# A change to a kernel

A Trainium2 kernel in Tile. Each change is traced through the code before it is run; then its result is given, and at the end why.

## The inputs

From the reference program:

~~~python
D_MODEL = 1024
BATCH = 1
SEQ = 256
DEPTH = 2
N_A_LAYERS = DEPTH // 2
N_B_LAYERS = DEPTH - N_A_LAYERS
MLSTM_HEADS = 4
MLSTM_INNER = 2 * D_MODEL
MLSTM_HEAD_DIM = MLSTM_INNER // MLSTM_HEADS
CONV_WIDTH = 4
MLSTM_CHUNK = 128
ATTN_HEADS = 16
ATTN_HEAD_DIM = D_MODEL // ATTN_HEADS
MOBA_BLOCK = 256
MOBA_TOPK = 3
MOBA_QCHUNK = 32
N_EXPERTS = 16
N_GROUPS = 4
EXPERTS_PER_GROUP = N_EXPERTS // N_GROUPS
MOE_TOPK = 2
D_FF_EXPERT = 512
MOE_ROW_BLOCK = 256
DEEPNORM_ALPHA = (2.0 * DEPTH) ** 0.25
DEEPNORM_BETA = (8.0 * DEPTH) ** -0.25
LN_EPS = 1e-5
N_MOD_PER_LAYER = 6
kernel_name = 'hybrid_mlstm_moba_groupmoe'
~~~

The reference program's inputs, by name, type and shape:

~~~text
x: float32 [1, 256, 1024]
c: float32 [1, 1024]
w_ada: float32 [1024, 14336]
b_ada: float32 [14336]
ln_g: float32 [2, 2, 1024]
ln_b: float32 [2, 2, 1024]
a_w_in: float32 [1, 1024, 4096]
a_conv_w: float32 [1, 4, 2048]
a_conv_b: float32 [1, 2048]
a_wq: float32 [1, 4, 512, 512]
a_wk: float32 [1, 4, 512, 512]
a_wv: float32 [1, 4, 512, 512]
a_w_if: float32 [1, 2048, 8]
a_b_if: float32 [1, 8]
a_gn_g: float32 [1, 2048]
a_skip: float32 [1, 2048]
a_w_out: float32 [1, 2048, 1024]
b_w_kv: float32 [1024, 2048]
b_wq: float32 [1, 1024, 1024]
b_wo: float32 [1, 1024, 1024]
moe_w_router: float32 [1024, 16]
moe_b_router: float32 [16]
moe_w_gate: float32 [2, 16, 1024, 512]
moe_w_up: float32 [2, 16, 1024, 512]
moe_w_down: float32 [2, 16, 512, 1024]
~~~

## The kernel

This version passes the check below. Parts that the changes do not touch are left out, as marked.

~~~python
from collections import deque
from contextlib import ExitStack
import numpy as np
import concourse.bass as bass
import concourse.tile as tile
from concourse import mybir
F32 = mybir.dt.float32
F32R = mybir.dt.float32r
BF16 = mybir.dt.bfloat16
I32 = mybir.dt.int32
AF = mybir.ActivationFunctionType
OP = mybir.AluOpType
AX = mybir.AxisListType
PSUM = bass.MemoryType.PSUM
P = 128
D = 1024
S = 256
NT = S // P
KD = D // P
DI = 2048
KI = DI // P
NH = 4
DH = DI // NH
AH = 16
E = 16
NG = 4
F = 512
SLOTS = 64
ALPHA = (2.0 * 2) ** 0.25
EPS = 1e-5
RING = 10
RING2 = 7
RATE = (1.0, 1.2, 1.2)
ON_PE = ()
AHEAD = 100
POOL_LO = 2
QZ = 3
BACC = dict(dynamic_dma_scratch_size=1024)
BIG = 1e30
PC = {}
_o = 0
for _n, _w in (("c", KD), ("bada", 112), ("lng", 32), ("lnb", 32), ("cb", KI), ("gn", KI), ("skip", KI),
               ("cw", 4 * KI), ("wif", KI * 8), ("wr", KD * E), ("bif", 2), ("br", E)):
    PC[_n] = (_o, _w)
    _o += _w
NPC = _o
CS = {}
_o = 0
for _n, _w in (("ident", P), ("hide", S), ("dist", 384), ("before", P), ("iota", SLOTS), ("idx", E), ("sel4", 32), ("self", 12), ("selr", E)):
    CS[_n] = (_o, _w)
    _o += _w
NCS = _o
def constants():
    a = np.zeros((P, NCS), np.float32)
    p = np.arange(P)[:, None]
    f = np.arange(P)[None, :]
    def put(name, v):
        o, w = CS[name]
        a[:, o:o + w] = v
    put("ident", np.eye(P))
    tri = np.where(p <= f, 0.0, BIG)
    put("hide", np.concatenate([tri, np.zeros((P, P))], 1))
    dd = (p - f).astype(np.float64)
    put("dist", np.concatenate([np.where(dd >= 0, dd, BIG), dd + P, np.where(dd >= 0, dd, BIG)], 1))
    put("before", (p < f))
    put("iota", np.arange(SLOTS)[None, :])
    put("idx", np.arange(E)[None, :])
    put("sel4", (p % 32 == 0))
    m = np.zeros((P, 12))
    for g in range(4):
        for j in range(4):
            m[32 * g + j, j] = 1
            m[32 * g + 4 + j, 4 + j] = 1
    put("self", m)
    m = np.zeros((P, E))
    for g in range(4):
        for j in range(E):
            m[32 * g + j, j] = 1
    put("selr", m)
    return a
def body(tc, **aps):
    with ExitStack() as ctx:
        _body(ctx, tc, **aps)
def _body(ctx, tc, x, w_ada, a_w_in, a_wq, a_wk, a_wv, a_w_out, b_w_kv, b_wq, b_wo, moe_w_gate, moe_w_up,
          moe_w_down, pc, rows, cst, out):
    nc = tc.nc
    V, A, G, T = nc.vector, nc.scalar, nc.gpsimd, nc.tensor
    keep = ctx.enter_context(tc.tile_pool(name="keep", bufs=1))
    small = ctx.enter_context(tc.tile_pool(name="small", bufs=2))
    ring = ctx.enter_context(tc.tile_pool(name="ring", bufs=RING))
    psA = ctx.enter_context(tc.tile_pool(name="psA", bufs=4, space=PSUM))
    psB = ctx.enter_context(tc.tile_pool(name="psB", bufs=4, space=PSUM))
    def bankA(name):
        return psA.tile([P, 512], F32, tag="A", name=name)
    def bankB(name):
        return psB.tile([P, 512], F32, tag="B", name=name)
    cs = keep.tile([P, NCS], F32, name="cs")
    pk = keep.tile([P, NPC], F32, name="pk")
    xt = keep.tile([P, NT, D], F32, name="xt")
    rw = keep.tile([P, P], F32, name="rw")
    G.memset(rw, 0.0)
    A.dma_start(pk[:, 0:KD], pc[:, 0:KD])
    A.dma_start(cs[:, 0:P], cst[:, 0:P])
    for q in range(4):
        A.dma_start(xt[:, :, 256 * q:256 * q + 256], x[:, 256 * q:256 * q + 256].rearrange("(t p) d -> p t d", p=P))
        if q == 0:
            A.dma_start(pk[:, KD:], pc[:, KD:])
    def C(name):
        o, w = CS[name]
        return cs[:, o:o + w]
    def K(name):
        o, w = PC[name]
        return pk[:, o:o + w]
    ident = C("ident")
    more = []
    work = []
    count = [0]
    def piece(name, src):
        count[0] += 1
        q = RING2 / (RING + RING2)
        pool = more[0] if more and int(count[0] * q) != int((count[0] - 1) * q) else ring
        t = pool.tile([P, 2048], F32, tag="w", name=name)
        v = t.rearrange("p (a b) -> p a b", b=src.shape[1])
        nc.sync.dma_start(v, src.rearrange("(k p) n -> p k n", p=P))
        return v
    def cols(w, j, name):
        v = [piece(f"{name}_{i}", w[512 * i:512 * i + 512, 512 * j:512 * j + 512]) for i in range(2)]
        return lambda k: v[k // 4][:, k % 4, :]
    turn = [0]
    def split(pool, src, name, n=512):
        hi = pool.tile([P, n], F32R, tag="whi", name=f"{name}h")
        lo = pool.tile([P, n], F32R, tag="wlo", name=f"{name}l")
        turn[0] += 1
        A.copy(hi, src)
        (G if turn[0] % POOL_LO == 0 else V).tensor_tensor(lo, src, hi.bitcast(F32), op=OP.subtract)
        return hi, lo
    def split_at(tile_, src):
        A.copy(tile_[:, 0, :], src)
        V.tensor_tensor(tile_[:, 1, :], src, tile_[:, 0, :].bitcast(F32), op=OP.subtract)
        return tile_[:, 0, :], tile_[:, 1, :]
    def split_to(hi, lo, src):
        A.copy(hi, src)
        V.tensor_tensor(lo, src, hi.bitcast(F32), op=OP.subtract)
    def mm3(ps, l, r, start, stop):
        T.matmul(ps, l[0], r[0], start=start, stop=False, skip_group_check=True)
        T.matmul(ps, l[0], r[1], start=False, stop=False, skip_group_check=True)
        T.matmul(ps, l[1], r[0], start=False, stop=stop, skip_group_check=True)
    def dense_cm(pool, w, ks, act, banks, name, part=None):
        for i, k in enumerate(ks):
            if part is not None and i not in part:
                continue
            pump()
            with tc.high_priority(AHEAD):
                hi, lo = split(pool, w(k), f"{name}{k}")
            h, l = act(i)
            for c in range(4):
                o = banks[c // 2][:, 256 * (c % 2):256 * (c % 2) + 256]
                mm3(o, (hi[:, P * c:P * c + P], lo[:, P * c:P * c + P]), (h, l), i == 0 and c % 2 == 0, i == len(ks) - 1)
    def dense_tm(pool, w, ks, act, banks, name):
        for i, k in enumerate(ks):
            pump()
            with tc.high_priority(AHEAD):
                wp = split(pool, w(k), f"{name}{k}")
            for t in range(NT):
                mm3(banks[t], act(i, t), wp, i == 0, i == len(ks) - 1)
    mod = keep.tile([P, 14, KD], F32, name="mod")
    coef = keep.tile([P, 8, KD], F32, name="coef")
    csil = keep.tile([P, KD], F32, name="csil")
    epsc = keep.tile([P, 1], F32, name="epsc")
    ones = keep.tile([P, 32], F32, name="ones")
# ... lines 171 to 174 left out
    before = keep.tile([P, P], BF16, name="before")
    onesq = keep.tile([P, P], BF16, name="onesq")
    G.memset(onesq, 1.0)
    def is_gate(j):
        return j < 12 and j % 3 == 2
    def ada_columns(j, hf, mr):
        pt = bankB(f"adat{j}_{hf}")
        q = slice(64 * hf, 64 * hf + 64)
        for b in range(2):
            T.transpose(pt[:, 64 * b:64 * b + 64], mr[q, P * b:P * b + P], ident[q, q])
        k = 4 * hf
        V.tensor_tensor(mod[:, j, k:k + 4].rearrange("p (g b) -> p b g", b=2),
                        pt[:, 0:P].rearrange("p (b g z) -> p b g z", b=2, g=2)[:, :, :, 0],
                        K("bada")[:, 8 * j + k:8 * j + k + 4].rearrange("p (g b) -> p b g", b=2), op=OP.add)
    def ada_load(j, hf, i):
        return piece(f"ada{j}_{hf}_{i}", w_ada[512 * i:512 * i + 512, D * j + 512 * hf:D * j + 512 * hf + 512])
    def ada_sum(j, hf, red, accs):
# ... lines 192 to 200 left out
        if not is_gate(j):
            mr = small.tile([P, 256], F32, tag="cv", name=f"mr{j}_{hf}")
        elif hf == 0:
            mr = gaterow[j] = keep.tile([P, 256], F32, tag=f"mr{j % 2}", name=f"mr{j}")
# ... lines 205 to 209 left out
    def ada_columns(j, hf, mr):
        pt = bankB(f"adat{j}_{hf}")
        q = slice(64 * hf, 64 * hf + 64)
        for b in range(2):
            T.transpose(pt[:, 64 * b:64 * b + 64], mr[q, P * b:P * b + P], ident[q, q])
        k = 4 * hf
        V.tensor_tensor(mod[:, j, k:k + 4].rearrange("p (g b) -> p b g", b=2),
                        pt[:, 0:P].rearrange("p (b g z) -> p b g z", b=2, g=2)[:, :, :, 0],
                        K("bada")[:, 8 * j + k:8 * j + k + 4].rearrange("p (g b) -> p b g", b=2), op=OP.add)
    def ada_end(j, hf, red, accs, delay):
        mr = ada_sum(j, hf, red, accs)
        for _ in range(delay):
            yield 0
        if not is_gate(j):
            ada_columns(j, hf, mr)
    def ada_steps(j, hf, nacc=1, delay=8):
        acc = [work[0].tile([P, 512], F32, tag="adacc", name=f"adacc{j}_{hf}_{i}") for i in range(nacc)]
# ... lines 227 to 237 left out
        for _ in range(delay):
            yield 0
        yield from ada_end(j, hf, ones, acc, delay // 4)
    def ada_pe(j, hf, delay=2):
# ... lines 242 to 247 left out
        pr = work[0].tile([P, 512], F32, tag="adacc", name=f"adapr{j}_{hf}")
        A.copy(pr, ps)
        yield 8
        for _ in range(delay):
            yield 0
        yield from ada_end(j, hf, C("sel4"), [pr], delay)
    def run_all(g):
        for _ in g:
            pass
# ... lines 257 to 259 left out
    def step(g):
        try:
            return next(g)
        except StopIteration:
            return None
    def pump():
        for g in list(tail):
            if step(g) is None:
                tail.remove(g)
        rate[1] = min(rate[1] + rate[0], 4.0)
        while todo and rate[1] >= 1:
            r = step(todo[0])
            if r:
                rate[1] -= r
            else:
                tail.append(todo.popleft())
    def ada_all():
        for q in (tail, todo):
            while q:
                run_all(q.popleft())
    def queue(js, r):
        rate[0] = r
        todo.extend((ada_pe if j in ON_PE else ada_steps)(j, hf) for j in js for hf in range(2))
    def gate_rows(j):
        gt = keep.tile([P, D], F32, tag="gate", name=f"gate{j}")
        for h in range(2):
            pg = bankB(f"adag{j}_{h}")
            for g in range(2):
                q = 2 * h + g
                T.matmul(pg[:, 256 * g:256 * g + 256], ident[:, 32 * q:32 * q + 1].to_broadcast([P, P]), gaterow[j],
                         start=True, stop=True)
            A.activation(gt[:, 512 * h:512 * h + 512], pg, AF.Identity, bias=ones[:, 0:1])
        return gt
    def coefs(i, ln, jsh, ks=slice(0, KD)):
        sc = coef[:, 2 * i, :]
        sh = coef[:, 2 * i + 1, :]
        V.tensor_scalar(sc[:, ks], mod[:, jsh + 1, ks], 1.0, None, op0=OP.add)
        if ln is None:
            V.tensor_copy(sh[:, ks], mod[:, jsh, ks])
        else:
            V.tensor_tensor(sh, sc, K("lnb")[:, 8 * ln:8 * ln + 8], op=OP.mult)
            V.tensor_tensor(sh, sh, mod[:, jsh, :], op=OP.add)
            V.tensor_tensor(sc, sc, K("lng")[:, 8 * ln:8 * ln + 8], op=OP.mult)
        return sc, sh
    def ln_rows(ln, pool, tag, scale):
        t = pool.tile([P, 2, D], F32, tag=tag, name=f"lnrow{ln}")
        for q in range(2):
            for h in range(2):
                pg = bankB(f"lnps{ln}_{q}_{h}")
                for z in range(4):
                    r = 32 * q + 8 * ln + 4 * h + z
                    T.matmul(pg[:, P * z:P * z + P], ident[:, r:r + 1].to_broadcast([P, P]), rw, start=True, stop=True)
                A.activation(t[:, q, 512 * h:512 * h + 512], pg, AF.Copy, scale=scale)
        return t
    def modulated(src, emit, name, k2s=range(KD // 2)):
        for k2 in k2s:
            pt = bankB(f"{name}{k2}")
            for kk in range(2):
                k = 2 * k2 + kk
                for t in range(NT):
                    T.transpose(pt[:, 256 * kk + P * t:256 * kk + P * t + P], src[:, t, P * k:P * k + P], ident)
            for kk in range(2):
                emit(2 * k2 + kk, pt[:, 256 * kk:256 * kk + 256], k2 % 2)
    def affine(dst, ps, sc, sh, k, odd):
        if odd:
            V.tensor_scalar(dst, ps, sc[:, k:k + 1], sh[:, k:k + 1], op0=OP.mult, op1=OP.add)
        else:
            A.activation(dst, ps, AF.Identity, bias=sh[:, k:k + 1], scale=sc[:, k:k + 1])
    def affine_split(hi, lo, sc, sh, nm):
        def emit(k, ps, odd):
            t = small.tile([P, S], F32, tag="cv", name=f"{nm}{k}")
            affine(t, ps, sc, sh, k, odd)
            split_to(hi[:, k, :], lo[:, k, :], t)
        return emit
    def rstd_of(dst, var):
        A.activation(dst, var, AF.Sqrt, bias=epsc)
        V.reciprocal(dst, dst)
    def add_gated(t, h, y, gate, name):
        c = slice(512 * h, 512 * h + 512)
        tmp = small.tile([P, 512], F32, tag="lntmp", name=f"lntmp{name}{t}{h}")
        V.tensor_tensor(tmp, y, gate[:, c], op=OP.mult)
        V.tensor_tensor(xt[:, t, c], xt[:, t, c], tmp, op=OP.add)
    def ln_stats(t, y, gate, name):
        st = small.tile([P, 2, 6], F32, tag="lnst", name=f"lnst{name}{t}")
        mv = small.tile([P, 2], F32, tag="lnmv", name=f"lnmv{name}{t}")
        rs = small.tile([P, 1], F32, tag="lnrs", name=f"lnrs{name}{t}")
        for h in range(2):
            if y is not None:
                add_gated(t, h, y[h], gate, name)
            V.bn_stats(st[:, h, :], xt[:, t, 512 * h:512 * h + 512])
        V.bn_aggr(mv, st)
        rstd_of(rs, mv[:, 1:2])
        return mv[:, 0:1], rs
    def normalise(t, st, on_act=False):
        if on_act:
            nb = small.tile([P, 1], F32, tag="lnnb", name=f"lnnb{count[0]}_{t}")
            V.scalar_tensor_tensor(nb, st[0], -1.0, st[1], op0=OP.mult, op1=OP.mult)
            A.activation(xt[:, t, :], xt[:, t, :], AF.Identity, bias=nb, scale=st[1])
            return
        V.tensor_scalar(xt[:, t, :], xt[:, t, :], st[0], st[1], op0=OP.subtract, op1=OP.mult)
    def ln_affine(row):
        for t in range(NT):
            G.tensor_tensor(xt[:, t, :], xt[:, t, :], row[:, 0, :], op=OP.mult)
            G.tensor_tensor(xt[:, t, :], xt[:, t, :], row[:, 1, :], op=OP.add)
    actx = ExitStack()
    pa = actx.enter_context(tc.tile_pool(name="pa", bufs=1))
    work.append(actx.enter_context(tc.tile_pool(name="worka", bufs=2)))
    ph = pa.tile([P, KD, S], F32R, name="hh")
    pl_ = pa.tile([P, KD, S], F32R, name="hl")
    xc = pa.tile([P, KI, S], F32, name="xc")
    vall = pa.tile([P, NH, NT, DH], F32, tag="vall", name="vall")
    sT = pa.tile([P, NH, 384], F32, name="sT")
    wif = pa.tile([P, KI, 32], F32, name="wif")
    G.memset(wif, 0.0)
    G.tensor_copy(wif[:, :, 0:8], K("wif").rearrange("p (k j) -> p k j", j=8))
    wsp = actx.enter_context(tc.tile_pool(name="wsp", bufs=5))
    hide = C("hide")
    cw = K("cw").rearrange("p (j k) -> p j k", j=4)
    win = {}
    banks = [[(bankA, bankB)[h // 2](f"xm{h}_{i}") for i in range(2)] for h in range(3)]
    hact = lambda k: (ph[:, k, :], pl_[:, k, :])
    def xm_dense(h, w, banks, part):
        dense_cm(wsp, w, range(KD), hact, banks, f"win{h}_", part)
    sc, sh = coef[:, 0, :], mod[:, 0, :]
    def start_ada(q):
        ps = bankB(f"adas{q}")
        for m in (1, 0):
            w = piece(f"ada{m}_{q}", w_ada[:, D * m + 256 * q:D * m + 256 * q + 256])
            acc = work[0].tile([P, 2, 256], F32, tag="adacc", name=f"adacc{m}_{q}")
# ... lines 389 to 396 left out
        mr = small.tile([P, 256], F32, tag="cv", name=f"mrs{q}")
# ... lines 398 to 406 left out
    def start_loads(q):
# ... lines 408 to 415 left out
        if q == 1:
            A.dma_start(cs[:, P:], cst[:, P:])
            A.dma_start(rw[0:96, :], rows)
            G.tensor_copy(before, C("before"))
    def start_dense(q, hs=range(3)):
        for h in hs:
            xm_dense(h, lambda k: win[h, k], banks[h], range(2 * q, 2 * q + 2))
# ... lines 423 to 430 left out
    def xm_part(h, banks=None):
# ... lines 432 to 434 left out
        xm = pa.tile([P, 4, 3 + S], F32, tag="xm", name=f"xm{h}")
# ... lines 436 to 438 left out
        mh = pa.tile([P, 4, S], F32R, tag="mh", name=f"mh{h}")
        ml = pa.tile([P, 4, S], F32R, tag="ml", name=f"ml{h}")
        split_to(mh, ml, xm[:, :, 3:3 + S])
        cv = pa.tile([P, 4, S], F32, tag="q", name=f"cv{h}")
# ... lines 443 to 446 left out
                    V.tensor_scalar(cv[:, c, :], xm[:, c, 0:S], cw[:, 0, n:n + 1], K("cb")[:, n:n + 1], op0=OP.mult, op1=OP.add)
# ... lines 448 to 450 left out
        ch = pa.tile([P, 4, S], F32R, tag="ch", name=f"ch{h}")
        cl = pa.tile([P, 4, S], F32R, tag="cl", name=f"cl{h}")
        split_to(ch, cl, xc[:, 4 * h:4 * h + 4, :])
        return mh, ml, ch, cl
    def qkv_part(h, parts):
# ... lines 456 to 461 left out
        qT = pa.tile([P, 4, S], F32, tag="q", name=f"qT{h}")
        kT = pa.tile([P, 4, S], F32, tag="k", name=f"kT{h}")
# ... lines 464 to 475 left out
    def gates_part():
# ... lines 477 to 480 left out
        sif = pa.tile([P, S], F32, name="sif")
# ... lines 482 to 485 left out
        r1 = [small.tile([NH, 2, S], F32, tag="lntmp", name=f"grow{i}") for i in range(2)]
        gi, gf, ge, gu = [r1[i // 2][:, i % 2, :] for i in range(4)]
        gl, gd = [small.tile([NH, S], F32, tag="cv", name=f"growa{i}") for i in range(2)]
        gb, gz = [work[0].tile([NH, 384], F32, tag="arg", name=f"growb{i}")[:, 0:S] for i in range(2)]
        gg, gm = ge, gu
        V.tensor_scalar(gi, pg2[0:NH, 0:S], K("bif")[0:NH, 0:1], None, op0=OP.add)
        V.tensor_scalar(gf, pg2[0:NH, S:2 * S], K("bif")[0:NH, 1:2], None, op0=OP.add)
        V.scalar_tensor_tensor(ge, gf, -1.0, gf, op0=OP.mult, op1=OP.min)
        A.activation(ge, ge, AF.Exp)
        V.tensor_scalar(gu, ge, 1.0, None, op0=OP.add)
        A.activation(gl, gu, AF.Ln)
        V.tensor_scalar(gd, gu, -1.0, None, op0=OP.add)
        V.tensor_tensor(gd, ge, gd, op=OP.subtract)
        V.reciprocal(gu, gu)
        V.tensor_tensor(gd, gd, gu, op=OP.mult)
        V.tensor_tensor(gl, gl, gd, op=OP.add)
        V.scalar_tensor_tensor(gf, gf, 0.0, gl, op0=OP.min, op1=OP.subtract)
        G.memset(gz, 0.0)
        V.tensor_tensor_scan(gb, gf, gz, 0.0, op0=OP.add, op1=OP.add)
        V.tensor_tensor(gg, gi, gb, op=OP.subtract)
        gM = pa.tile([P, S], F32, name="gM")
# ... lines 507 to 509 left out
        A.activation(gm, gm, AF.Exp, scale=-1.0)
        pcol = bankB("pgcol")
        for t in range(NT):
            T.transpose(pcol[:, 8 * t:8 * t + 4], gg[:, P * t:P * t + P], ident[0:NH, 0:NH])
            T.transpose(pcol[:, 8 * t + 4:8 * t + 8], gm[:, P * t:P * t + P], ident[0:NH, 0:NH])
        gcol = pa.tile([P, NT, 8], F32, name="gcol")
        V.tensor_copy(gcol, pcol[:, 0:16].rearrange("p (t j) -> p t j", t=2))
        return gM, gcol
    def decay_part(h, gM, gcol):
        pm = bankB(f"pm{h}")
        T.matmul(pm[:, 0:S], ident[:, h:h + 1].to_broadcast([P, P]), gM, start=True, stop=True)
        arg = work[0].tile([P, 384], F32, tag="arg", name=f"arg{h}")
        V.scalar_tensor_tensor(arg[:, 0:S], pm[:, 0:S], gcol[:, 0, h:h + 1], hide, op0=OP.subtract, op1=OP.max)
        V.scalar_tensor_tensor(arg[:, S:384], pm[:, P:S], gcol[:, 1, h:h + 1], hide[:, 0:P], op0=OP.subtract, op1=OP.max)
        A.activation(arg, arg, AF.Exp, scale=-1.0)
        V.tensor_tensor(sT[:, h, :], sT[:, h, :], arg, op=OP.mult)
    start_dense(3, range(1))
# ... lines 527 to 536 left out
    def z_dense(h, part):
        if h not in zs:
            zs[h] = cols(a_w_in, 4 + h, f"wz{h}"), [(bankA if h < 2 else bankB)(f"z{h}_{i}") for i in range(2)]
        dense_cm(wsp, zs[h][0], range(KD), hact, zs[h][1], f"wz{h}_", part)
    def z_out(h):
        sz = pa.tile([P, 4, S], F32, tag=("q", "k")[h % 2], name=f"sz{h}")
        for i in range(2):
            A.activation(sz[:, 2 * i:2 * i + 2, :], zs[h][1][i].rearrange("p (a b) -> p a b", a=2), AF.Silu)
        return sz
    def z_part(h):
        z_dense(h, range(KD))
        return z_out(h)
# ... lines 549 to 556 left out
    dr = small.tile([P, S], F32, tag="cv", name="denrow")
# ... lines 558 to 561 left out
    den = pa.tile([P, NT, NH], F32, name="den")
    pdv = pdt[:, 0:S].rearrange("p (t h z) -> p t h z", t=NT, h=NH)[:, :, :, 0]
    V.scalar_tensor_tensor(den, pdv, -1.0, gcol[:, :, 4:8], op0=OP.mult, op1=OP.max)
    V.tensor_tensor(den, den, pdv, op=OP.max)
    V.reciprocal(den, den)
    den2 = pa.tile([P, NT, NH], F32, name="den2")
    V.tensor_tensor(den2, den, den, op=OP.mult)
    def num_part(h):
# ... lines 570 to 576 left out
        mv = small.tile([P, NT, 2], F32, tag="gnmv", name=f"gnmv{h}")
        for t in range(NT):
            st = small.tile([P, 6], F32, tag="gnst", name=f"gnst{h}_{t}")
            V.bn_stats(st, nums[t])
            V.bn_aggr(mv[:, t, :], st)
        sg = small.tile([P, NT], F32, tag="sg", name=f"sg{h}")
# ... lines 583 to 585 left out
        hn = pa.tile([P, NT, DH], F32, tag="ch", name=f"hn{h}")
        nb = small.tile([P, NT], F32, tag="gnnb", name=f"gnnb{h}")
# ... lines 588 to 591 left out
    def act_part(h, hn):
        ah = pa.tile([P, 4, S], F32R, tag=("mh", "cl")[h % 2], name=f"ah{h}")
        al = pa.tile([P, 4, S], F32R, tag=("ml", "xm")[h % 2], name=f"al{h}")
        for c2 in range(2):
# ... lines 596 to 600 left out
            for c in range(2):
                n = 4 * h + 2 * c2 + c
                u = small.tile([P, S], F32, tag="cv", name=f"u{n}")
                A.activation(u, pt[:, 256 * c:256 * c + 256], AF.Copy, scale=K("gn")[:, n:n + 1])
                V.scalar_tensor_tensor(u, xc[:, n, :], K("skip")[:, n:n + 1], u, op0=OP.mult, op1=OP.add)
# ... lines 606 to 608 left out
    def wout_load(h):
        return [piece(f"wout{h}_{hf}", a_w_out[512 * h:512 * h + 512, 512 * hf:512 * hf + 512]) for hf in range(2)]
    def wout_part(h, w, ahl):
        ws = {}
        late = pa.tile([P, 4, 2, 512], F32R, tag="vall", name="wlate") if h == 3 else None
# ... lines 614 to 638 left out
        gate = wout_part(h, w, ahl)
# ... lines 640 to 643 left out
    def moe(layer, y, gate1, last):
        ln0 = 2 * layer
        jm = 6 * layer + 3
        with ExitStack() as mc:
            more.append(mc.enter_context(tc.tile_pool(name=f"ring2{layer}", bufs=RING2)))
            mc.callback(more.clear)
            pm = mc.enter_context(tc.tile_pool(name=f"pm{layer}", bufs=1))
            p2 = mc.enter_context(tc.tile_pool(name=f"pmd{layer}", bufs=2))
            sc, sh = coefs(1, ln0, jm)
            wr = pm.tile([P, KD, 32], F32, name=f"wr{layer}")
            G.memset(wr, 0.0)
            wk = K("wr").rearrange("p (k e) -> p k e", e=E)
            V.tensor_tensor(wr[:, :, 0:E], wk, sc.unsqueeze(2).to_broadcast([P, KD, E]), op=OP.mult)
            pl = bankB(f"pl{layer}")
            for k in range(KD):
                T.matmul(pl[:, 0:NT * E].rearrange("p (t e) -> p t e", t=NT), sh[:, k:k + 1].to_broadcast([P, P]),
                         wk[:, k, :].unsqueeze(1).to_broadcast([P, NT, E]), start=(k == 0), stop=False, skip_group_check=True)
            xT = p2.tile([P, NT, KD, P], F32, tag="xe", name=f"xT{layer}")
            xh = pm.tile([P, NT, D], F32R, name=f"xh{layer}")
            xl = pm.tile([P, NT, D], F32R, name=f"xl{layer}")
            for t in range(NT):
# ... lines 665 to 675 left out
                lr = small.tile([P, P], F32, tag="cv", name=f"lr{layer}_{t}")
# ... lines 677 to 681 left out
            def sm(nm, shape, dt=F32):
                return pm.tile([P] + shape, dt, name=f"{nm}_{layer}")
            def bc(t, n):
                return t.unsqueeze(len(t.shape)).to_broadcast(list(t.shape) + [n])
# ... lines 686 to 694 left out
                V.scalar_tensor_tensor(ss[:, t, :], pe[:, t, :], s2[:, t:t + 1], K("br"), op0=OP.mult, op1=OP.add)
            def losses(dst, s):
                for d, ge, lt in ((1, 0, 1), (2, 2, 2), (3, 1, 0)):
                    V.tensor_tensor(dst[:, :, d:4, ge], s[:, :, 0:4 - d], s[:, :, d:4], op=OP.is_ge)
                    V.tensor_tensor(dst[:, :, 0:4 - d, lt], s[:, :, 0:4 - d], s[:, :, d:4], op=OP.is_lt)
# ... lines 700 to 726 left out
            W = sm("W", [NT, E])
# ... lines 728 to 733 left out
            def onehot(q):
                oh = ohs[q] = p2.tile([P, NT, 4, SLOTS], F32R, tag="oh", name=f"onehot{layer}_{q}")
                for t in range(NT):
                    V.tensor_tensor(oh[:, t], bc(pos[:, t, 4 * q:4 * q + 4], SLOTS),
                                    C("iota").unsqueeze(1).to_broadcast([P, 4, SLOTS]), op=OP.is_equal)
# ... lines 739 to 743 left out
            W2 = sm("W2", [NT, E])
            V.scalar_tensor_tensor(W2, pos, float(SLOTS), W, op0=OP.is_ge, op1=OP.mult)
            ohT = {}
            wsl = sm("wsl", [E // 2])
            def slots(t, e, n):
                return ohs[e // 4][:, t, e % 4:e % 4 + n, :].rearrange("p e s -> p (e s)")
            def gather(q):
                xe = p2.tile([P, KD, 256], F32, tag="xe", name=f"xe{layer}_{q}")
                for k2 in range(KD // 2):
                    ps = bankB(f"ga{layer}_{q}_{k2}")
                    for kk in range(2):
                        k = 2 * k2 + kk
                        n = 0
                        for t in range(NT):
                            for src in (xh, xl):
                                T.matmul(ps[:, 256 * kk:256 * kk + 256], src[:, t, P * k:P * k + P], slots(t, 4 * q, 4),
                                         start=(n == 0), stop=(n == 3))
                                n += 1
                    for kk in range(2):
                        k = 2 * k2 + kk
                        affine(xe[:, k, :], ps[:, 256 * kk:256 * kk + 256], sc, sh, k, k2 % 2)
                return xe
            def slots_T(b):
                pt = bankB(f"oT{layer}_{b}")
                for t in range(NT):
                    T.transpose(pt[:, P * t:P * t + P], slots(t, 2 * b, 2).bitcast(F32), ident)
                for t in range(NT):
                    T.matmul(pt[:, 256:256 + E], slots(t, 2 * b, 2).bitcast(F32), W[:, t, :], start=(t == 0), stop=(t == NT - 1))
                ohT[b] = p2.tile([P, S], F32R, tag="ohT", name=f"ohT{layer}_{b}")
                V.tensor_copy(ohT[b], pt[:, 0:S])
                for z in range(2):
                    V.tensor_copy(wsl[64 * z:64 * z + 64, b:b + 1], pt[64 * z:64 * z + 64, 256 + 2 * b + z:257 + 2 * b + z])
            def expert_loads(b, ws, n):
                for i in range(len(ws), n):
                    e, z = 2 * b + i % 2, (i // 2) % 2
                    if i < 8:
                        w = (moe_w_gate, moe_w_up)[i // 4]
                        ws.append(piece(f"w{layer}_{b}_{i}", w[layer, e, 512 * z:512 * z + 512, :]))
                    else:
                        ws.append(piece(f"w{layer}_{b}_{i}", moe_w_down[layer, e, :, 512 * z:512 * z + 512]))
                return ws
            def experts(b, xe, ws, between=None):
                pg = bankA(f"pg{layer}_{b}")
                pu = bankA(f"pu{layer}_{b}")
                for ps, w2 in ((pg, ws[0:4]), (pu, ws[4:8])):
                    for k in range(KD):
                        for z in range(2):
                            T.matmul(ps[64 * z:64 * z + 64, :], xe[:, k, P * (b % 2) + 64 * z:P * (b % 2) + 64 * z + 64],
                                     w2[2 * (k // 4) + z][:, k % 4, :], start=(k == 0), stop=(k == KD - 1))
                    if between is not None and ps is pg:
                        between()
                a = p2.tile([P, F], F32, tag="a", name=f"a{layer}_{b}")
                A.activation(a, pg, AF.Silu)
                V.tensor_tensor(a, a, pu, op=OP.mult)
                pt = bankB(f"aT{layer}_{b}")
                for k in range(4):
                    T.transpose(pt[:, P * k:P * k + P], a[:, P * k:P * k + P], ident)
                aT = p2.tile([P, 4, P], F32, tag="aT", name=f"aT{layer}_{b}")
                A.copy(aT, pt.rearrange("p (k s) -> p k s", k=4))
                for h in range(2):
                    c = slice(512 * h, 512 * h + 512)
                    py = bankA(f"py{layer}_{b}_{h}")
                    for k in range(4):
                        for z in range(2):
                            T.matmul(py[64 * z:64 * z + 64, :], aT[:, k, 64 * z:64 * z + 64],
                                     ws[8 + 2 * h + z][:, k, :], start=(k == 0), stop=(k == 3))
                    yh = p2.tile([P, 512], F32R, tag="yh", name=f"yh{layer}_{b}_{h}")
                    yl = p2.tile([P, 512], F32R, tag="yl", name=f"yl{layer}_{b}_{h}")
                    A.activation(yh, py, AF.Copy, scale=wsl[:, b:b + 1])
                    V.scalar_tensor_tensor(yl, py, wsl[:, b:b + 1], yh.bitcast(F32), op0=OP.mult, op1=OP.subtract)
                    for t in range(NT):
                        po = bankB(f"po{layer}_{b}_{t}{h}")
                        T.matmul(po, ohT[b][:, P * t:P * t + P], yh, start=True, stop=False)
                        T.matmul(po, ohT[b][:, P * t:P * t + P], yl, start=False, stop=True)
                        add_gated(t, h, po, gate, f"e{layer}_{b}_")
            def overflow():
                with tc.tile_pool(name=f"ov{layer}", bufs=1) as po_:
                    h2 = p2.tile([P, KD, S], F32, tag="xe", name=f"oh2_{layer}")
                    for t in range(NT):
                        for h in range(2):
                            c = slice(512 * h, 512 * h + 512)
                            tmp = small.tile([P, 512], F32, tag="lntmp", name=f"oxh{layer}_{t}{h}")
                            V.tensor_tensor(tmp, xh[:, t, c].bitcast(F32), xl[:, t, c].bitcast(F32), op=OP.add)
                            pt = bankB(f"oxT{layer}_{t}{h}")
                            for k in range(4):
                                T.transpose(pt[:, P * k:P * k + P], tmp[:, P * k:P * k + P], ident)
                            for k in range(4):
                                affine(h2[:, 4 * h + k, P * t:P * t + P], pt[:, P * k:P * k + P], sc, sh, 4 * h + k, 1)
                    cnt = po_.tile([P, 1], F32, name=f"ocnt{layer}")
                    V.memset(cnt, 0.0)
                    with tc.For_i(0, E, 1) as e:
                        sel = po_.tile([P, E], F32, name=f"osel{layer}")
                        wc = po_.tile([P, NT], F32, name=f"owc{layer}")
                        V.tensor_scalar(sel, C("idx"), cnt, None, op0=OP.is_equal)
                        V.tensor_scalar(cnt, cnt, 1.0, None, op0=OP.add)
                        for t in range(NT):
                            s2 = po_.tile([P, E], F32, name=f"os2{layer}_{t}")
                            V.tensor_tensor(s2, W2[:, t, :], sel, op=OP.mult)
                            V.tensor_reduce(wc[:, t:t + 1], s2, axis=AX.X, op=OP.add)
                        for t in range(NT):
                            pg = bankA(f"opg{layer}_{t}")
                            pu = bankA(f"opu{layer}_{t}")
                            for ps, w in ((pg, moe_w_gate), (pu, moe_w_up)):
                                for k in range(KD):
                                    wt = small.tile([P, 512], F32, tag="lntmp", name=f"ow{layer}")
                                    nc.sync.dma_start(wt, w[layer, bass.ds(e, 1), P * k:P * k + P, :].rearrange("a p n -> p (a n)"))
                                    T.matmul(ps, h2[:, k, P * t:P * t + P], wt, start=(k == 0), stop=(k == KD - 1))
                            a = p2.tile([P, F], F32, tag="a", name=f"oa{layer}_{t}")
                            A.activation(a, pg, AF.Silu)
                            V.tensor_tensor(a, a, pu, op=OP.mult)
                            pt = bankB(f"oaT{layer}_{t}")
                            for k in range(4):
                                T.transpose(pt[:, P * k:P * k + P], a[:, P * k:P * k + P], ident)
                            aT = p2.tile([P, 4, P], F32, tag="aT", name=f"oaT{layer}_{t}s")
                            V.tensor_copy(aT, pt.rearrange("p (k s) -> p k s", k=4))
                            for h in range(2):
                                py = bankA(f"opy{layer}_{t}{h}")
                                for k in range(4):
                                    wt = small.tile([P, 512], F32, tag="lntmp", name=f"ow{layer}")
                                    nc.sync.dma_start(wt, moe_w_down[layer, bass.ds(e, 1), P * k:P * k + P,
                                                                     512 * h:512 * h + 512].rearrange("a p n -> p (a n)"))
                                    T.matmul(py, aT[:, k, :], wt, start=(k == 0), stop=(k == 3))
                                c = slice(512 * h, 512 * h + 512)
                                tmp = small.tile([P, 512], F32, tag="lntmp", name=f"oy{layer}_{t}{h}")
                                V.scalar_tensor_tensor(tmp, py, wc[:, t:t + 1], gate[:, c], op0=OP.mult, op1=OP.mult)
                                V.tensor_tensor(xt[:, t, c], xt[:, t, c], tmp, op=OP.add)
            ws = expert_loads(0, [], 12)
            xe = gather(0)
            gate = None
            def between():
                nonlocal gate
                slots_T(0)
                ln_affine(ln_rows(ln0, p2, "xe", ALPHA))
                gate = gate_rows(jm + 2)
            for b in range(E // 2):
                experts(b, xe, ws, None if b else between)
                if b + 1 < E // 2:
                    ws = expert_loads(b + 1, [], min(RING, 12) if b == 4 else 12)
                    if b % 2:
                        onehot((b + 1) // 2)
                        xe = gather((b + 1) // 2)
                    slots_T(b + 1)
                if b == 4:
                    n = nc.values_load(mxi[0:1, 0:1], min_val=0, max_val=S)
                    with tc.If(n > SLOTS):
                        overflow()
                    expert_loads(b + 1, ws, 12)
            if last:
                row = ln_rows(ln0 + 1, p2, "xe", 1.0)
            for t in range(NT):
                st = ln_stats(t, None, None, f"n{layer}")
                if last:
                    V.scalar_tensor_tensor(xt[:, t, :], xt[:, t, :], st[0], row[:, 0, :], op0=OP.subtract, op1=OP.mult)
                    V.scalar_tensor_tensor(xt[:, t, :], xt[:, t, :], st[1], row[:, 1, :], op0=OP.mult, op1=OP.add)
                    nc.sync.dma_start(out[P * t:P * t + P, :], xt[:, t, :])
                else:
                    normalise(t, st)
    moe(0, yA, gate, False)
    bctx = ExitStack()
    pb = bctx.enter_context(tc.tile_pool(name="pb", bufs=1))
    work[0] = bctx.enter_context(tc.tile_pool(name="workb", bufs=2))
    pb3 = bctx.enter_context(tc.tile_pool(name="pb3", bufs=3))
    wsp = bctx.enter_context(tc.tile_pool(name="wspb", bufs=4))
    kh = pb.tile([P, KD, S], F32R, tag="kh", name="kh")
    kl = pb.tile([P, KD, S], F32R, tag="kl", name="kl")
    qh = pb.tile([P, KD, S], F32R, name="qh")
    ql = pb.tile([P, KD, S], F32R, name="ql")
# ... lines 911 to 913 left out
    kT = pb.tile([P, KD, S], F32, name="bkT")
    vv = pb.tile([P, NT, D], F32, name="bv")
    qzs = [pb.tile([P, 2, 2, S], F32, name=f"qz{i}") for i in range(QZ)]
# ... lines 917 to 919 left out
    dist = C("dist")
    def k_part(i):
        w = cols(b_w_kv, i, f"wk_{i}")
        banks = [bankA(f"bk{i}_{c}") for c in range(2)]
        dense_cm(wsp, w, range(KD), lambda k: (kh[:, k, :], kl[:, k, :]), banks, f"bk{i}_")
        for c in range(2):
            A.copy(kT[:, 4 * i + 2 * c:4 * i + 2 * c + 2, :], banks[c].rearrange("p (a b) -> p a b", a=2))
    def v_part(i):
        w = cols(b_w_kv, 2 + i, f"wv_{i}")
        banks = [bankA(f"bv{i}_{t}") for t in range(NT)]
        dense_tm(wsp, w, range(KD), lambda k, t: (kh[:, k, P * t:P * t + P], kl[:, k, P * t:P * t + P]), banks, f"bv{i}_")
        for t in range(NT):
            A.copy(vv[:, t, 512 * i:512 * i + 512], banks[t])
    def q_part(i):
        w = cols(b_wq, i, f"wq_{i}")
        banks = [bankA(f"bq{i}_{c}") for c in range(2)]
        dense_cm(wsp, w, range(KD), lambda k: (qh[:, k, :], ql[:, k, :]), banks, f"bq{i}_")
        for c2 in range(2):
            pv = banks[c2].rearrange("p (a b) -> p a b", a=2)
            qz = qzs[(2 * i + c2) % QZ]
            V.tensor_scalar(qz[0:64, 0], pv[0:64], 0.125, None, op0=OP.mult)
            V.tensor_scalar(qz[64:128, 1], pv[64:128], 0.125, None, op0=OP.mult)
    def scores(e):
        qz = qzs[(e // 2) % QZ]
        sb = pb3.tile([P, 2, 384], F32, tag="sb", name=f"sb{e}")
# ... lines 945 to 950 left out
        mx = small.tile([P, NT, 2], F32, tag="mx", name=f"mx{e}")
        sm_ = small.tile([P, NT, 2], F32, tag="smx", name=f"smx{e}")
# ... lines 953 to 961 left out
    def attend(e, sb):
        po = bankA(f"bo{e}")
        for par in range(2):
# ... lines 965 to 968 left out
            pT = pb3.tile([P, 384], F32, tag="pT", name=f"bpT{h}")
# ... lines 970 to 978 left out
    oh_ = pb.tile([P, KD, S], F32R, tag="oh", name="oh_")
    ol_ = pb.tile([P, KD, S], F32R, name="ol_")
# ... lines 981 to 1004 left out
    def wo_mm(t, hf, k, wp):
        mm3(yB[t][hf], (oh_[:, k, P * t:P * t + P], ol_[:, k, P * t:P * t + P]), wp, k == 0, k == KD - 1)
# ... lines 1007 to 1013 left out
    late = [pb.tile([P, 2, 2, 512], F32R, tag=n, name=f"{n}_wo") for n in ("kh", "kl")]
# ... lines 1015 to 1019 left out
    gate = gate_rows(8)
# ... lines 1021 to 1026 left out
_BIG = ['x', 'w_ada', 'a_w_in', 'a_wq', 'a_wk', 'a_wv', 'a_w_out', 'b_w_kv', 'b_wq', 'b_wo', 'moe_w_gate', 'moe_w_up',
        'moe_w_down']
_OUT = (S, D)
# ... lines 1030 to 1046 left out
def kernel(**inputs):
# ... lines 1048 to 1052 left out
    for n, a in arr.items():
        feeds[f"in_{n}_dram"] = a
        args[n] = nc.dram_tensor(f"in_{n}_dram", a.shape, mybir.dt.from_np(a.dtype), kind="ExternalInput").ap()
    args["out"] = nc.dram_tensor("out_0_dram", _OUT, F32, kind="ExternalOutput").ap()
# ... lines 1057 to 1061 left out
~~~

## The check

Each version is built for the chip and then run in the instruction-level simulator with its race detector on. The run must end, and the outputs must be finite and agree with the reference within bounds. A version can fail by a data race, a semaphore race, a deadlock, NaN or inf, wrong values, a read of memory that it has not written, or a refusal by the build. The simulator fills memory that was never written with NaN and refuses most reads of bytes that still belong to an earlier tile. Tile gives a tile its slot at its first write; tiles of one tag take their slots in the order in which the code first writes them, while other ready work may be reordered; a deadlock over slots is found when the kernel is built.

## Change 1, to the kernel above

~~~diff
--- before.py
+++ after.py
@@ -29,7 +29,7 @@
 ALPHA = (2.0 * 2) ** 0.25
 EPS = 1e-5
 RING = 10
-RING2 = 7
+RING2 = 9
 RATE = (1.0, 1.2, 1.2)
 ON_PE = ()
 AHEAD = 100
@@ -37,25 +37,26 @@
 QZ = 3
 BACC = dict(dynamic_dma_scratch_size=1024)
 BIG = 1e30
-PC = {}
-_o = 0
-for _n, _w in (("c", KD), ("bada", 112), ("lng", 32), ("lnb", 32), ("cb", KI), ("gn", KI), ("skip", KI),
-               ("cw", 4 * KI), ("wif", KI * 8), ("wr", KD * E), ("bif", 2), ("br", E)):
-    PC[_n] = (_o, _w)
-    _o += _w
-NPC = _o
-CS = {}
-_o = 0
-for _n, _w in (("ident", P), ("hide", S), ("dist", 384), ("before", P), ("iota", SLOTS), ("idx", E), ("sel4", 32), ("self", 12), ("selr", E)):
-    CS[_n] = (_o, _w)
-    _o += _w
-NCS = _o
+def _columns(groups):
+    at, span, o = {}, [], 0
+    for g, names in enumerate(groups):
+        o0 = o
+        for n, w in names:
+            at[n] = (g, o - o0, w)
+            o += w
+        span.append((o0, o - o0))
+    return at, span, o
+PC, PC_SPAN, NPC = _columns(((("c", KD), ("bada", 112), ("lng", 32), ("lnb", 32), ("wr", KD * E), ("br", E)),
+                             (("cb", KI), ("gn", KI), ("skip", KI), ("cw", 4 * KI), ("wif", KI * 8), ("bif", 2))))
+CS, CS_SPAN, NCS = _columns(((("ident", P), ("iota", SLOTS), ("idx", E), ("sel4", 32), ("selr", E)),
+                             (("hide", S), ("before", P), ("self", 12)), (("dist", 384),)))
 def constants():
     a = np.zeros((P, NCS), np.float32)
     p = np.arange(P)[:, None]
     f = np.arange(P)[None, :]
     def put(name, v):
-        o, w = CS[name]
+        g, o, w = CS[name]
+        o += CS_SPAN[g][0]
         a[:, o:o + w] = v
     put("ident", np.eye(P))
     tri = np.where(p <= f, 0.0, BIG)
@@ -94,23 +95,27 @@
         return psA.tile([P, 512], F32, tag="A", name=name)
     def bankB(name):
         return psB.tile([P, 512], F32, tag="B", name=name)
-    cs = keep.tile([P, NCS], F32, name="cs")
-    pk = keep.tile([P, NPC], F32, name="pk")
+    cs = {0: keep.tile([P, CS_SPAN[0][1]], F32, name="cs")}
+    pk = {0: keep.tile([P, PC_SPAN[0][1]], F32, name="pk")}
     xt = keep.tile([P, NT, D], F32, name="xt")
     rw = keep.tile([P, P], F32, name="rw")
     G.memset(rw, 0.0)
-    A.dma_start(pk[:, 0:KD], pc[:, 0:KD])
-    A.dma_start(cs[:, 0:P], cst[:, 0:P])
+    A.dma_start(pk[0][:, 0:KD], pc[:, 0:KD])
+    A.dma_start(cs[0][:, 0:P], cst[:, 0:P])
     for q in range(4):
         A.dma_start(xt[:, :, 256 * q:256 * q + 256], x[:, 256 * q:256 * q + 256].rearrange("(t p) d -> p t d", p=P))
         if q == 0:
-            A.dma_start(pk[:, KD:], pc[:, KD:])
+            A.dma_start(pk[0][:, KD:], pc[:, KD:PC_SPAN[0][1]])
     def C(name):
-        o, w = CS[name]
-        return cs[:, o:o + w]
+        g, o, w = CS[name]
+        return cs[g][:, o:o + w]
     def K(name):
-        o, w = PC[name]
-        return pk[:, o:o + w]
+        g, o, w = PC[name]
+        return pk[g][:, o:o + w]
+    def load_group(pool, tiles, spans, src, g):
+        o, w = spans[g]
+        tiles[g] = pool.tile([P, w], F32, name=f"group{len(tiles)}_{w}")
+        A.dma_start(tiles[g], src[:, o:o + w])
     ident = C("ident")
     more = []
     work = []
@@ -305,12 +310,14 @@
         t = pool.tile([P, 2, D], F32, tag=tag, name=f"lnrow{ln}")
         for q in range(2):
             for h in range(2):
-                pg = bankB(f"lnps{ln}_{q}_{h}")
-                for z in range(4):
-                    r = 32 * q + 8 * ln + 4 * h + z
-                    T.matmul(pg[:, P * z:P * z + P], ident[:, r:r + 1].to_broadcast([P, P]), rw, start=True, stop=True)
-                A.activation(t[:, q, 512 * h:512 * h + 512], pg, AF.Copy, scale=scale)
+                A.activation(t[:, q, 512 * h:512 * h + 512], ln_bank(ln, q, h, bankB), AF.Copy, scale=scale)
         return t
+    def ln_bank(ln, q, h, bank):
+        pg = bank(f"lnps{ln}_{q}_{h}")
+        for z in range(4):
+            r = 32 * q + 8 * ln + 4 * h + z
+            T.matmul(pg[:, P * z:P * z + P], ident[:, r:r + 1].to_broadcast([P, P]), rw, start=True, stop=True)
+        return pg
     def modulated(src, emit, name, k2s=range(KD // 2)):
         for k2 in k2s:
             pt = bankB(f"{name}{k2}")
@@ -369,11 +376,11 @@
     xc = pa.tile([P, KI, S], F32, name="xc")
     vall = pa.tile([P, NH, NT, DH], F32, tag="vall", name="vall")
     sT = pa.tile([P, NH, 384], F32, name="sT")
+    load_group(pa, pk, PC_SPAN, pc, 1)
     wif = pa.tile([P, KI, 32], F32, name="wif")
     G.memset(wif, 0.0)
     G.tensor_copy(wif[:, :, 0:8], K("wif").rearrange("p (k j) -> p k j", j=8))
     wsp = actx.enter_context(tc.tile_pool(name="wsp", bufs=5))
-    hide = C("hide")
     cw = K("cw").rearrange("p (j k) -> p j k", j=4)
     win = {}
     banks = [[(bankA, bankB)[h // 2](f"xm{h}_{i}") for i in range(2)] for h in range(3)]
@@ -414,7 +421,8 @@
             for k in range(4):
                 win[2, 2 * q + k] = v[:, k, :]
         if q == 1:
-            A.dma_start(cs[:, P:], cst[:, P:])
+            A.dma_start(cs[0][:, P:], cst[:, P:CS_SPAN[0][1]])
+            load_group(pa, cs, CS_SPAN, cst, 1)
             A.dma_start(rw[0:96, :], rows)
             G.tensor_copy(before, C("before"))
     def start_dense(q, hs=range(3)):
@@ -516,6 +524,7 @@
         V.tensor_copy(gcol, pcol[:, 0:16].rearrange("p (t j) -> p t j", t=2))
         return gM, gcol
     def decay_part(h, gM, gcol):
+        hide = C("hide")
         pm = bankB(f"pm{h}")
         T.matmul(pm[:, 0:S], ident[:, h:h + 1].to_broadcast([P, P]), gM, start=True, stop=True)
         arg = work[0].tile([P, 384], F32, tag="arg", name=f"arg{h}")
@@ -658,7 +667,7 @@
             for k in range(KD):
                 T.matmul(pl[:, 0:NT * E].rearrange("p (t e) -> p t e", t=NT), sh[:, k:k + 1].to_broadcast([P, P]),
                          wk[:, k, :].unsqueeze(1).to_broadcast([P, NT, E]), start=(k == 0), stop=False, skip_group_check=True)
-            xT = p2.tile([P, NT, KD, P], F32, tag="xe", name=f"xT{layer}")
+            xT = pm.tile([P, NT, KD, P], F32, tag="xe", name=f"xT{layer}")
             xh = pm.tile([P, NT, D], F32R, name=f"xh{layer}")
             xl = pm.tile([P, NT, D], F32R, name=f"xl{layer}")
             for t in range(NT):
@@ -748,7 +757,7 @@
             def slots(t, e, n):
                 return ohs[e // 4][:, t, e % 4:e % 4 + n, :].rearrange("p e s -> p (e s)")
             def gather(q):
-                xe = p2.tile([P, KD, 256], F32, tag="xe", name=f"xe{layer}_{q}")
+                xe = pm.tile([P, KD, 256], F32, tag="xe", name=f"xe{layer}_{q}")
                 for k2 in range(KD // 2):
                     ps = bankB(f"ga{layer}_{q}_{k2}")
                     for kk in range(2):
@@ -792,13 +801,13 @@
                                      w2[2 * (k // 4) + z][:, k % 4, :], start=(k == 0), stop=(k == KD - 1))
                     if between is not None and ps is pg:
                         between()
-                a = p2.tile([P, F], F32, tag="a", name=f"a{layer}_{b}")
+                a = pm.tile([P, F], F32, tag="a", name=f"a{layer}_{b}")
                 A.activation(a, pg, AF.Silu)
                 V.tensor_tensor(a, a, pu, op=OP.mult)
                 pt = bankB(f"aT{layer}_{b}")
                 for k in range(4):
                     T.transpose(pt[:, P * k:P * k + P], a[:, P * k:P * k + P], ident)
-                aT = p2.tile([P, 4, P], F32, tag="aT", name=f"aT{layer}_{b}")
+                aT = pm.tile([P, 4, P], F32, tag="aT", name=f"aT{layer}_{b}")
                 A.copy(aT, pt.rearrange("p (k s) -> p k s", k=4))
                 for h in range(2):
                     c = slice(512 * h, 512 * h + 512)
@@ -818,7 +827,7 @@
                         add_gated(t, h, po, gate, f"e{layer}_{b}_")
             def overflow():
                 with tc.tile_pool(name=f"ov{layer}", bufs=1) as po_:
-                    h2 = p2.tile([P, KD, S], F32, tag="xe", name=f"oh2_{layer}")
+                    h2 = pm.tile([P, KD, S], F32, tag="xe", name=f"oh2_{layer}")
                     for t in range(NT):
                         for h in range(2):
                             c = slice(512 * h, 512 * h + 512)
@@ -848,13 +857,13 @@
                                     wt = small.tile([P, 512], F32, tag="lntmp", name=f"ow{layer}")
                                     nc.sync.dma_start(wt, w[layer, bass.ds(e, 1), P * k:P * k + P, :].rearrange("a p n -> p (a n)"))
                                     T.matmul(ps, h2[:, k, P * t:P * t + P], wt, start=(k == 0), stop=(k == KD - 1))
-                            a = p2.tile([P, F], F32, tag="a", name=f"oa{layer}_{t}")
+                            a = pm.tile([P, F], F32, tag="a", name=f"oa{layer}_{t}")
                             A.activation(a, pg, AF.Silu)
                             V.tensor_tensor(a, a, pu, op=OP.mult)
                             pt = bankB(f"oaT{layer}_{t}")
                             for k in range(4):
                                 T.transpose(pt[:, P * k:P * k + P], a[:, P * k:P * k + P], ident)
-                            aT = p2.tile([P, 4, P], F32, tag="aT", name=f"oaT{layer}_{t}s")
+                            aT = pm.tile([P, 4, P], F32, tag="aT", name=f"oaT{layer}_{t}s")
                             V.tensor_copy(aT, pt.rearrange("p (k s) -> p k s", k=4))
                             for h in range(2):
                                 py = bankA(f"opy{layer}_{t}{h}")
@@ -873,7 +882,12 @@
             def between():
                 nonlocal gate
                 slots_T(0)
-                ln_affine(ln_rows(ln0, p2, "xe", ALPHA))
+                for h in range(2):
+                    for q, (a, b) in enumerate(((OP.mult, OP.mult), (OP.mult, OP.add))):
+                        pg = ln_bank(ln0, q, h, bankB)
+                        for t in range(NT):
+                            x_ = xt[:, t, 512 * h:512 * h + 512]
+                            V.scalar_tensor_tensor(x_, (x_, pg)[q], ALPHA, (pg, x_)[q], op0=a, op1=b)
                 gate = gate_rows(jm + 2)
             for b in range(E // 2):
                 experts(b, xe, ws, None if b else between)
@@ -889,12 +903,16 @@
                         overflow()
                     expert_loads(b + 1, ws, 12)
             if last:
-                row = ln_rows(ln0 + 1, p2, "xe", 1.0)
+                row = [[ln_bank(ln0 + 1, q, h, bankA) for h in range(2)] for q in range(2)]
             for t in range(NT):
                 st = ln_stats(t, None, None, f"n{layer}")
                 if last:
-                    V.scalar_tensor_tensor(xt[:, t, :], xt[:, t, :], st[0], row[:, 0, :], op0=OP.subtract, op1=OP.mult)
-                    V.scalar_tensor_tensor(xt[:, t, :], xt[:, t, :], st[1], row[:, 1, :], op0=OP.mult, op1=OP.add)
+                    for h in range(2):
+                        c = slice(512 * h, 512 * h + 512)
+                        V.scalar_tensor_tensor(xt[:, t, c], xt[:, t, c], st[0], row[0][h], op0=OP.subtract, op1=OP.mult)
+                    for h in range(2):
+                        c = slice(512 * h, 512 * h + 512)
+                        V.scalar_tensor_tensor(xt[:, t, c], xt[:, t, c], st[1], row[1][h], op0=OP.mult, op1=OP.add)
                     nc.sync.dma_start(out[P * t:P * t + P, :], xt[:, t, :])
                 else:
                     normalise(t, st)
@@ -917,6 +935,7 @@
     for z in qzs:
         G.memset(z[64:128, 0], 0.0)
         G.memset(z[0:64, 1], 0.0)
+    load_group(pb, cs, CS_SPAN, cst, 2)
     dist = C("dist")
     def k_part(i):
         w = cols(b_w_kv, i, f"wk_{i}")
~~~

### Trace

1. Hunks in order.
- `RING2` goes from 7 to 9: two more 8 KiB slots in `ring2{layer}`, and a new share in `piece`.
- `PC` and `CS` become grouped tables of triples; `constants` follows them.
- `cs` and `pk` become dictionaries. Group 0 sits in `keep`; `C` and `K` are adapted, and `load_group` is added.
- `ln_bank` is taken out of `ln_rows`, with the bank function as a parameter.
- Group 1 of `pc` is loaded into `pa`, and the body-level `hide` is removed.
- In `start_loads(1)` the rest of group 0 and group 1 of `cst` are loaded.
- `decay_part` fetches `hide` itself.
- `xT`, `xe`, `h2` (tag "xe"), `a` and `aT` move from `p2` (bufs=2) to `pm` (bufs=1).
- `between` applies the layer norm affine on Vector straight from PSUM.
- The last layer's rows stay in four `bankA` banks.
- `dist` is loaded into `pb` before layer B.

2. Column tables. Group 0 of `PC`: 8+112+32+32+128+16 = 328. Group 1: 16+16+16+64+128+2 = 242. The sum is 570; the old sum 8+112+32+32+16+16+16+64+128+128+2+16 is also 570. `CS` groups: 128+64+16+32+16 = 256, 256+128+12 = 396, and 384, so 1036 as before. `put` adds `CS_SPAN[g][0]`, so each constant lands inside its span. The loads `pc[:, KD:328]` into `pk[0][:, KD:]` (320 columns) and `cst[:, P:256]` into `cs[0][:, P:]` (128 columns) match in width. The host packing of `pc` lies in left-out lines (`lay_out`, `kernel`); whether it follows the dictionary's order cannot be seen, and nothing is concluded from it.

3. Is each group written before it is read? `load_group(pa, pk, PC_SPAN, pc, 1)` stands above `K("wif")` and `K("cw")`. `load_group(pa, cs, CS_SPAN, cst, 1)` stands above `G.tensor_copy(before, C("before"))`, and `before` itself lives in `keep`. `hide` is read in `decay_part`, whose call follows the loads. `C("iota")`, `C("idx")`, `K("wr")`, `K("br")`, `K("lng")` and `K("lnb")`, which `moe` and `coefs` use, are all in group 0. `dist` is read after `load_group(pb, cs, CS_SPAN, cst, 2)`. Names are `group1_242`, `group1_396` and `group2_384`, all distinct. Other uses of `hide` or `self` in left-out lines cannot be checked.

4. Space in `moe`, in bytes per partition. Growth: 2 × 8192 = 16384. Savings: `cs` 4144 − 1024 = 3120, `pk` 2280 − 1312 = 968, one "xe" slot 8192, one `a` 2048, one `aT` 2048; total 16376. The raw difference is +8. With each tile rounded up to 32 bytes, `cs` saves 4160 − 1024 = 3136 and `pk` 2304 − 1312 = 992, total 16416, so the use falls by 32. The absolute total cannot be formed because several tiles are left out. In phase A, groups 0 and 1 together are smaller than the old full tiles, and in phase B groups 0 and 2 are too.

5. `between`. The old result was `ALPHA*(x*g + b)`. For q=0 the new operation is `(x_ * ALPHA) * pg`. For q=1 it is `(pg * ALPHA) + x_`. Their composition gives `ALPHA*x*g + ALPHA*b`, equal. Each instruction has one PSUM tensor input and one SBUF input, which agrees with the Trainium skill's PSUM page: at most one tensor input of a VectorE instruction may be in PSUM. The output `x_` equals one input element for element. The four `bankB` tiles are each used up before the tag needs them again, and `gate_rows` follows. That closes on values and on banks.

6. Last layer. Four `bankA` tiles hold `row[q][h]`, which is all four buffers. After `experts(7)` no later `bankA` tile is written until both token tiles have been normalised, and `ln_stats` uses none. The two half-width passes compute `(x − mean)*g`, then `*rstd + b`; the values match the old ones.

7. The single "xe" slot: who holds it, and for how long? First holder: `xT`, read for the router logits (partly in left-out lines). `gather(0)` then writes `xe_0` from `xh` and `xl` and the one-hot slots. Those follow from the routing, so `xT`'s release does not depend on `xe_0` in any printed line.
- b=0: `experts(0)` reads columns 0..127 of each `xe_0[:, k]`. `b % 2` is 0, so no new gather.
- b=1: `experts(1)` reads columns 128..255. Then `gather(1)` writes `xe_1`, whose `affine` waits for experts(1)'s matmuls, which are earlier on PE. No cycle.
- b=3: `experts(3)` finishes with `xe_1`, then `xe = gather((b + 1) // 2)` makes `xe_2`. No cycle.
- b=4: `experts(4)` reads columns 0..127 of `xe_2`. `b % 2` is 0, so `xe_2` stays the current tile.

8. What happens next in trip b=4? The lines are `with tc.If(n > SLOTS):` and `overflow()`. The branch is traced whatever the runtime value is. Inside it, `h2 = pm.tile([P, KD, S], F32, tag="xe", name=f"oh2_{layer}")` asks for a slot of the same tag, and its first write is `affine(h2[:, 4 * h + k, ...], ...)`.
Is `xe_2` free by then? Trip b=5 calls `experts(5, xe, ws, None)` with the same `xe_2`. Its matmuls read `xe[:, k, P * (b % 2) + 64 * z : ...]`, that is columns 128..255. A tile is released only after all its accessors, so `xe_2`'s release comes after those matmuls.

9. Could `experts(5)` run ahead of the block? An `If` block is scheduled as one unit and nothing outside can be interleaved with it, so once it is entered its first write to `h2` needs a slot that only later code frees. Moving the gate and up matmuls of `experts(5)` in front of the block would be the only escape. Its two last weight pieces are loaded by `expert_loads(b + 1, ws, 12)` after the block, and its `add_gated` updates to `xt` follow the block's own updates of `xt` in program order. Those final reads do not release `xe_2`; the gate and up matmuls do. They use pieces 0..7, already loaded before the block. Yet they sit behind the block's instructions on PE: `pg5` and `pu5` are `bankA` tiles of tag "A", written in code order after the `opg`, `opu` and `opy` tiles inside the block. They cannot be written before those. The cycle is closed: `h2` needs `xe_2`'s release, that needs `experts(5)`'s matmuls into `pg5`, and `pg5` is behind `opg`, which reads `h2`.

10. Why did the old version not meet this? `p2` had two "xe" slots. At b=4 `xe_2` held one, and the other, last used by `xe_1`, was free for `h2`. The move to `pm` removes exactly that slot.

11. Remaining moves. `a` and `aT` with one buffer: in the block, `oa` needs `a_4`, whose readers (transposes in `experts(4)`) are before the block, and `aT_4`'s readers, the `py` matmuls, are too. Per trip, `a_{b+1}` waits for the transposes of `a_b`, which are earlier on PE. These cost overlap only. The larger `RING2` gives 19 ring slots against 12 pieces for one pair; only ten of the next pair's are requested before the block, at b=4.

12. Weighing. The slot cycle in layer 0 at b=4 exists on every schedule and for every input, since the branch is always built. Space is near neutral, and the host packing is unseen. Forecast: the build's scheduler finds no slot for `h2` and reports a deadlock.

Verdict before the run: it deadlocks (chance of passing: 5 in 100).

### Result

The version deadlocked.

~~~text
DeadlockException: Deadlock detected!
Tile oh2_0_4350 (needed by I-4346, BassTileConditionalBlock from kernel.py::902) is waiting for a slot of tag 'xe' of pool 'pm0' (bufs=1); all of that tag's slots are held by xe0_2_4155.
Tile w0_6_7_4716 (needed by I-4717, InstDMACopy from kernel.py::129) is waiting for a slot of tag 'w' of pool 'ring' (bufs=10); all of that tag's slots are held by w0_5_0_4303, w0_5_10_4604, w0_5_2_4307, w0_5_4_4311, w0_5_6_4315, w0_5_8_4319, w0_6_0_4702, w0_6_2_4706, w0_6_4_4710, w0_6_5_4712.
Tile w0_6_8_4718 (needed by I-4719, InstDMACopy from kernel.py::129) is waiting for a slot of tag 'w' of pool 'ring20' (bufs=9); all of that tag's slots are held by w0_5_11_4606, w0_5_1_4305, w0_5_3_4309, w0_5_5_4313, w0_5_7_4317, w0_5_9_4321, w0_6_1_4704, w0_6_3_4708, w0_6_6_4714.
If the tiles on a line above must be live at the same time, raise bufs= for their tag or give some of them another tag.
  line 1076, in kernel: with tile.TileContext(nc) as tc:
~~~

## Trying a fix

Steps 8 and 9 found it: `oh2_0` needs the one "xe" slot of `pm0`, held by `xe0_2` until `experts(5)`. The two "w" lines follow from that stall. The block needs a point where no `xe` is live: after `experts(5)`, before `gather(3)`; this adds no memory.

~~~diff
--- before.py
+++ after.py
@@ -893,14 +893,14 @@
                 experts(b, xe, ws, None if b else between)
                 if b + 1 < E // 2:
-                    ws = expert_loads(b + 1, [], min(RING, 12) if b == 4 else 12)
+                    ws = expert_loads(b + 1, [], min(RING, 12) if b == 5 else 12)
+                    if b == 5:
+                        n = nc.values_load(mxi[0:1, 0:1], min_val=0, max_val=S)
+                        with tc.If(n > SLOTS):
+                            overflow()
+                        expert_loads(b + 1, ws, 12)
                     if b % 2:
                         onehot((b + 1) // 2)
                         xe = gather((b + 1) // 2)
                     slots_T(b + 1)
-                if b == 4:
-                    n = nc.values_load(mxi[0:1, 0:1], min_val=0, max_val=S)
-                    with tc.If(n > SLOTS):
-                        overflow()
-                    expert_loads(b + 1, ws, 12)
             if last:
                 row = [[ln_bank(ln0 + 1, q, h, bankA) for h in range(2)] for q in range(2)]
~~~

`xe_2`, `a_5` and `aT_5` have their last readers in `experts(5)`, ahead of the block, and `gather(3)` writes `xe_3` only after `h2` is done. `xh`, `xl`, `W2` and `gate` still live there. The ten early pieces of pair 6 fit 19 ring slots once pair 5's are released. No tile is added. The risk left is a second fault behind the deadlock: space in an unprinted part, or the host packing of the column groups. It seems unlikely. Chance of passing: 85 in 100.

The patched version passed the check.

The run confirms that the schedule builds and the outputs agree; it was not run on a chip. It does not show whether `overflow()` ran, since the value of `n` is not printed. The patch cures the fault for the check and keeps `RING2 = 9` and every move to `pm`. The block now follows `experts(5)`. Between `experts(3)` and `gather(2)` the code offers another such gap.

## Why change 1 failed

The deciding rule comes from the code and the result: a tag with `bufs=1` serves one tile at a time, and a slot returns only after the last use of its tile. A `tc.If` body takes part in this when the block is ordered, whatever `n` is at run time. In the passing kernel `p2` with `bufs=2` protected these lines.

On a chip. The build stops while the instructions are being ordered, so no program exists and nothing reaches a chip.

The trace in hindsight. The forecast was right, and for the real cause. Steps 7 to 10 decided it, and they hold. The message confirms the pool, its single buffer and the holder.

The sums recount: 328 + 242 = 570, 256 + 396 + 384 = 1036, and 16384 − 16376 = 8 bytes.

Step 3's "whose call follows the loads" rests on left-out lines. So do the packing in step 2, the router reads of `xT` in step 7 and the unformed total in step 4. The deadlock does not settle the packing. The patched version's pass speaks for the packing, the group loads and the space. It keeps the Vector affine and the one-buffer `a` and `aT` too, and no second fault showed.

To carry over. When a tag loses buffers, list every tile of that tag, those inside a `tc.If` body included, and check that the slot for each tile's first write does not wait for code that can only run after that write. With one buffer, the tile held when the block is reached must have no use that can only run after the block if the block first writes another tile of that tag. A block is ordered as one unit and needs its slots even if its condition is false at run time.
